# A change to a kernel

A Trainium2 kernel in Tile. Each change is traced through the code before it is run; then its result is given, and at the end why.

## The inputs

From the reference program:

~~~python
D_MODEL = 2048
BATCH = 1
SEQ = 256
DEPTH = 2
N_A_LAYERS = DEPTH // 2
N_B_LAYERS = DEPTH - N_A_LAYERS
CHUNK = 128
A_EXPAND = 2
A_WIDTH = A_EXPAND * D_MODEL
A_GROUPS = 8
A_GROUP_DIM = A_WIDTH // A_GROUPS
B_HEADS = 16
B_HEAD_DIM = D_MODEL // B_HEADS
B_WIDTH = B_HEADS * B_HEAD_DIM
Q_BLOCK = 128
DN_ALPHA = (2.0 * DEPTH) ** 0.25
DN_BETA = (8.0 * DEPTH) ** -0.25
LN_EPS = 1e-5
kernel_name = "yoco_gmlp_stickbreaking_deepnorm"
_drawn_inputs = setup_inputs
def setup_inputs(seed: int = 0) -> dict:
    key = jax.random.key(seed)
    ks = jax.random.split(key, 16)
    f32 = jnp.float32
    x = jax.random.normal(ks[0], (BATCH, SEQ, D_MODEL), f32)
    a_w_in = jax.random.normal(ks[1], (N_A_LAYERS, D_MODEL, 3 * A_WIDTH), f32) * D_MODEL ** -0.5
    a_b_in = 0.02 * jax.random.normal(ks[2], (N_A_LAYERS, 3 * A_WIDTH), f32)
    a_vln_g = 1.0 + 0.02 * jax.random.normal(ks[3], (N_A_LAYERS, A_WIDTH), f32)
    a_vln_b = 0.02 * jax.random.normal(ks[4], (N_A_LAYERS, A_WIDTH), f32)
    a_w_s = jax.random.normal(ks[5], (N_A_LAYERS, A_GROUPS, CHUNK, CHUNK), f32) * CHUNK ** -0.5
    a_b_s = 1.0 + 0.02 * jax.random.normal(ks[6], (N_A_LAYERS, A_GROUPS, CHUNK), f32)
    a_w_out = jax.random.normal(ks[7], (N_A_LAYERS, A_WIDTH, D_MODEL), f32) * (A_WIDTH ** -0.5 * DN_BETA)
    kv_w = jax.random.normal(ks[8], (D_MODEL, 2 * B_WIDTH), f32) * D_MODEL ** -0.5
    b_w_in = jax.random.normal(ks[9], (N_B_LAYERS, D_MODEL, 2 * B_WIDTH), f32) * D_MODEL ** -0.5
    b_w_out = jax.random.normal(ks[10], (N_B_LAYERS, B_WIDTH, D_MODEL), f32) * (B_WIDTH ** -0.5 * DN_BETA)
    ln_g = 1.0 + 0.02 * jax.random.normal(ks[11], (DEPTH, D_MODEL), f32)
    ln_b = 0.02 * jax.random.normal(ks[12], (DEPTH, D_MODEL), f32)
    return {"x": x, "a_w_in": a_w_in, "a_b_in": a_b_in, "a_vln_g": a_vln_g, "a_vln_b": a_vln_b,
            "a_w_s": a_w_s, "a_b_s": a_b_s, "a_w_out": a_w_out, "kv_w": kv_w,
            "b_w_in": b_w_in, "b_w_out": b_w_out, "ln_g": ln_g, "ln_b": ln_b}
def setup_inputs(seed=0):
    import zlib
    import numpy as np
    out = dict(_drawn_inputs(seed))
    spreads = {}
    factors = {'a_b_in': 8.0, 'a_vln_g': 8.0, 'a_vln_b': 8.0, 'a_b_s': 8.0}
    for name, (base, spread) in spreads.items():
        noise = np.random.default_rng([zlib.crc32(name.encode()), seed]).standard_normal(out[name].shape)
        drawn = base * np.exp(spread * noise) if base else spread * noise
        out[name] = __import__('jax').numpy.asarray(drawn.astype(out[name].dtype))
    for name, factor in factors.items():
        out[name] = (out[name] * factor).astype(out[name].dtype)
    return out
~~~

## The kernel

This version passes the check below.

~~~python
from contextlib import ExitStack
import concourse.bass as bass
import concourse.tile as tile
from concourse import mybir
from concourse.masks import make_identity
from concourse._compat import with_exitstack
F32 = mybir.dt.float32
F32R = mybir.dt.float32r
AF = mybir.ActivationFunctionType
ALU = mybir.AluOpType
PSUM = bass.MemoryType.PSUM
P = 128
D = 2048
S = 256
NTOK = S // P
AW = 4096
G = 8
NT = 512
KD = D // P
KA = AW // P
HEADS = 16
HPT = NT // P
ALPHA = 4.0 ** 0.25
EPS = 1e-5
SCALE = float(P) ** -0.5
CK = 2
WB = 5
TAIL = 7
WARM = 8
@with_exitstack
def trunk_kernel(ctx, tc, x, xT, w_in, b_in, vln_g, vln_b, w_sT, b_sT, w_out, kv_w, bw_in, bw_out, ln_g, ln_b, out):
    nc = tc.nc
    const = ctx.enter_context(tc.tile_pool(name="const", bufs=1))
    wraw = ctx.enter_context(tc.tile_pool(name="wraw", bufs=5))
    wspl = ctx.enter_context(tc.tile_pool(name="wspl", bufs=WB))
    big = ctx.enter_context(tc.tile_pool(name="big", bufs=20))
    bcp = ctx.enter_context(tc.tile_pool(name="bcp", bufs=3))
    small = ctx.enter_context(tc.tile_pool(name="small", bufs=4))
    ps_acc = ctx.enter_context(tc.tile_pool(name="ps_acc", bufs=4, space=PSUM))
    ps_aux = ctx.enter_context(tc.tile_pool(name="ps_aux", bufs=4, space=PSUM))
    uid = [0]
    def nm(s):
        uid[0] += 1
        return f"{s}_{uid[0]}"
    def big_tile(shape, dt, s):
        return big.tile(shape, dt, tag="big", name=nm(s))
    def aux(s):
        return ps_aux.tile([P, NT], F32, tag="aux", name=nm(s))
    def bcast(row, q=nc.gpsimd):
        t = bcp.tile([P, NT], F32, tag="bc", name=nm("bc"))
        q.dma_start(t, row.partition_broadcast(P))
        return t
    def split(hi, lo, src):
        nc.scalar.copy(hi, src)
        nc.vector.tensor_tensor(out=lo, in0=src, in1=hi.bitcast(F32), op=ALU.subtract)
    def mm3(acc, ah, al, bh, bl, start, stop, **kw):
        nc.tensor.matmul(acc, lhsT=ah, rhs=bh, start=start, stop=False, **kw)
        nc.tensor.matmul(acc, lhsT=ah, rhs=bl, start=False, stop=False, **kw)
        nc.tensor.matmul(acc, lhsT=al, rhs=bh, start=False, stop=stop, **kw)
    ident = const.tile([P, P], F32, name="ident")
    make_identity(nc, ident)
    zrow = big_tile([P, NT], F32, "zrow")
    nc.vector.memset(zrow, 0.0)
    eps_t = const.tile([P, 1], F32, name="eps_t")
    nc.vector.memset(eps_t, EPS)
    lut = small.tile([P, 1], F32, tag="lut", name="lut", bufs=1)
    nc.scalar.activation(lut, eps_t, AF.Gelu_apprx_tanh)
    wz = big_tile([P, NT], F32R, "wz")
    nc.vector.tensor_copy(wz, zrow)
    warm = aux("warm")
    for i in range(WARM):
        nc.tensor.matmul(warm, lhsT=wz[:, 0:P], rhs=wz, start=(i == 0), stop=(i == WARM - 1))
    xTh = const.tile([P, KD, S], F32R, name="xTh")
    xTl = const.tile([P, KD, S], F32R, name="xTl")
    def load_chunk(wv, c, col0, spill=False, ahead=None):
        r = wraw.tile([P, CK, NT], F32, tag="raw", name=nm("raw"))
        src = wv[:, c * CK : (c + 1) * CK, col0 : col0 + NT]
        if not ahead:
            nc.sync.dma_start(r, src)
        if spill:
            wh, wl = big_tile([P, CK, NT], F32R, "wh"), big_tile([P, CK, NT], F32R, "wl")
        else:
            wh = wspl.tile([P, CK, NT], F32R, tag="wh", name=nm("wh"))
            wl = wspl.tile([P, CK, NT], F32R, tag="wl", name=nm("wl"))
        if ahead:
            for j in range(CK):
                ahead(j - CK)
                nc.sync.dma_start(r[:, j, :], src[:, j, :])
                split(wh[:, j, :], wl[:, j, :], r[:, j, :])
        else:
            split(wh, wl, r)
        return wh, wl
    def gemm(w, col0, nk, stat, evac, tail=0, head=0, ahead=None, halves=False):
        accs = [ps_acc.tile([P, NT], F32, tag="acc", name=nm("acc")) for _ in range(NTOK)]
        wv = w.rearrange("(k p) n -> p k n", p=P)
        nch = nk // CK
        wh, wl = [None] * nch, [None] * nch
        def load(c):
            halve = halves and c == 0
            if ahead and not halve:
                ahead(c)
            wh[c], wl[c] = load_chunk(wv, c, col0, spill=nch - tail <= c < nch - WB, ahead=ahead if halve else None)
        def use(c, toks):
            for j in range(CK):
                k = c * CK + j
                sh, sl = stat(k)
                for tok in toks:
                    ts = slice(tok * P, (tok + 1) * P)
                    mm3(accs[tok], sh[:, ts], sl[:, ts], wh[c][:, j, :], wl[c][:, j, :],
                        start=(k == 0), stop=(k == nk - 1))
        both = list(range(NTOK))
        for c in range(head):
            load(c)
            use(c, [0])
        for c in range(head):
            use(c, [1])
        for c in range(head, nch - tail):
            load(c)
            use(c, both)
        for c in range(nch - tail, nch):
            load(c)
            use(c, [0])
        if tail:
            evac(0, accs[0])
            for c in range(nch - tail, nch):
                use(c, [1])
            evac(1, accs[1])
        else:
            for tok in both:
                evac(tok, accs[tok])
    def rsqrt_var(mv, s):
        ve = small.tile([P, 1], F32, tag="ve", name=nm("ve"))
        nc.vector.tensor_scalar(out=ve, in0=mv[:, 1:2], scalar1=EPS, scalar2=None, op0=ALU.add)
        sd = small.tile([P, 1], F32, tag="sd", name=nm("sd"))
        nc.scalar.activation(sd, ve, AF.Sqrt)
        y0 = small.tile([P, 1], F32, tag="y0", name=nm("y0"))
        nc.vector.reciprocal(y0, sd)
        t = small.tile([P, 1], F32, tag="nt", name=nm("nt"))
        nc.vector.tensor_scalar(out=t, in0=y0, scalar1=y0, scalar2=ve, op0=ALU.mult, op1=ALU.mult)
        t2 = small.tile([P, 1], F32, tag="nt2", name=nm("nt2"))
        nc.vector.tensor_scalar(out=t2, in0=t, scalar1=-0.5, scalar2=1.5, op0=ALU.mult, op1=ALU.add)
        y1 = small.tile([P, 1], F32, tag="y1", name=nm(s))
        nc.vector.tensor_tensor(out=y1, in0=y0, in1=t2, op=ALU.mult)
        return y1
    def aggregate(stats, s):
        mv = small.tile([P, 2], F32, tag="mv", name=nm("mv"))
        nc.vector.bn_aggr(mv, stats)
        return mv, rsqrt_var(mv, s)
    def ln_apply(dst, src, mv, rstd, g, b):
        nc.vector.scalar_tensor_tensor(out=dst, in0=src, scalar=mv[:, 0:1], in1=g, op0=ALU.subtract, op1=ALU.mult)
        nc.vector.scalar_tensor_tensor(out=dst, in0=dst, scalar=rstd, in1=b, op0=ALU.mult, op1=ALU.add)
    xTv = xT.rearrange("(k p) t -> p k t", p=P)
    def load_xT(a, b, q):
        xr = big_tile([P, b - a, S], F32, "xTr")
        q.dma_start(xr, xTv[:, a:b, :])
        for i in range(a, b, 2):
            e = min(i + 2, b)
            split(xTh[:, i:e, :], xTl[:, i:e, :], xr[:, i - a : e - a, :])
    def xstat(k):
        return xTh[:, k, :], xTl[:, k, :]
    def x_ahead(c):
        if c < 0:
            load_xT(c + CK, c + CK + 1, nc.scalar)
        else:
            load_xT(c * CK, (c + 1) * CK, nc.sync)
    vt = []
    vstats = const.tile([P, NTOK, G, 6], F32, name="vstats")
    for n in range(G):
        v = big_tile([P, NTOK, NT], F32, "v")
        vt.append(v)
        bias = []
        def ahead(c, n=n, bias=bias):
            if n == 0:
                x_ahead(c)
            if c == 5:
                bias.append(bcast(b_in[AW + n * NT : AW + (n + 1) * NT], nc.sync))
        def evac_v(tok, acc, v=v, bias=bias, n=n):
            nc.vector.tensor_tensor(out=v[:, tok, :], in0=acc, in1=bias[0], op=ALU.add)
            nc.scalar.activation(v[:, tok, :], v[:, tok, :], AF.Gelu_apprx_tanh)
            nc.vector.bn_stats(vstats[:, tok, n, :], v[:, tok, :])
        gemm(w_in, AW + n * NT, KD, xstat, evac_v, ahead=ahead, halves=n == 0)
    wsh = big_tile([P, G, P], F32R, "wsh")
    wsl = big_tile([P, G, P], F32R, "wsl")
    wsr = big_tile([P, G, P], F32, "wsr")
    nc.sync.dma_start(wsr, w_sT.rearrange("g s t -> s g t"))
    nc.gpsimd.affine_select(out=wsr, in_=wsr, pattern=[[0, G], [1, P]], base=0, channel_multiplier=-1,
                            compare_op=ALU.is_ge, fill=0.0)
    split(wsh, wsl, wsr)
    bs = const.tile([P, G], F32, name="bs")
    nc.sync.dma_start(bs, b_sT)
    vmv, vrs = [], []
    for tok in range(NTOK):
        m, r = aggregate(vstats[:, tok, :, :], f"vrs{tok}")
        m2 = const.tile([P, 2], F32, name=f"vmv{tok}")
        r2 = const.tile([P, 1], F32, name=f"vrstd{tok}")
        nc.vector.tensor_copy(m2, m)
        nc.vector.tensor_copy(r2, r)
        vmv.append(m2)
        vrs.append(r2)
    zTh, zTl = [], []
    for n in range(G):
        gam = bcast(vln_g[n * NT : (n + 1) * NT])
        bet = bcast(vln_b[n * NT : (n + 1) * NT])
        v = vt[n]
        vh = big_tile([P, NTOK, NT], F32R, "vh")
        vl = big_tile([P, NTOK, NT], F32R, "vl")
        for tok in range(NTOK):
            ln_apply(v[:, tok, :], v[:, tok, :], vmv[tok], vrs[tok], gam, bet)
            split(vh[:, tok, :], vl[:, tok, :], v[:, tok, :])
        u = big_tile([P, NTOK, NT], F32, "u")
        ubias = bcast(b_in[n * NT : (n + 1) * NT])
        def evac_u(tok, acc, u=u, bias=ubias, vh=vh, vl=vl, n=n):
            nc.vector.tensor_tensor(out=u[:, tok, :], in0=acc, in1=bias, op=ALU.add)
            nc.scalar.activation(u[:, tok, :], u[:, tok, :], AF.Gelu_apprx_tanh)
            mp = aux("mix")
            mm3(mp, wsh[:, n, :], wsl[:, n, :], vh[:, tok, :], vl[:, tok, :], True, True)
            nc.vector.scalar_tensor_tensor(out=u[:, tok, :], in0=mp, scalar=bs[:, n : n + 1], in1=u[:, tok, :],
                                           op0=ALU.add, op1=ALU.mult)
        gemm(w_in, n * NT, KD, xstat, evac_u)
        gt = big_tile([P, NTOK, NT], F32, "g")
        gbias = bcast(b_in[2 * AW + n * NT : 2 * AW + (n + 1) * NT])
        def evac_g(tok, acc, gt=gt, bias=gbias, u=u):
            nc.vector.tensor_tensor(out=gt[:, tok, :], in0=acc, in1=bias, op=ALU.add)
            nc.scalar.activation(gt[:, tok, :], gt[:, tok, :], AF.Silu)
            nc.vector.tensor_tensor(out=gt[:, tok, :], in0=gt[:, tok, :], in1=u[:, tok, :], op=ALU.mult)
        gemm(w_in, 2 * AW + n * NT, KD, xstat, evac_g)
        zh = big_tile([P, HPT, S], F32R, "zh")
        zl = big_tile([P, HPT, S], F32R, "zl")
        zTh.append(zh)
        zTl.append(zl)
        for half in range(2):
            tp = aux("ztp")
            for kk in range(2):
                for tok in range(NTOK):
                    c = (2 * half + kk) * P
                    nc.tensor.transpose(out=tp[:, (kk * NTOK + tok) * P : (kk * NTOK + tok + 1) * P],
                                        in_=gt[:, tok, c : c + P], identity=ident)
            hs = slice(2 * half, 2 * half + 2)
            split(zh[:, hs, :], zl[:, hs, :], tp.rearrange("p (k t) -> p k t", k=2))
    def residual_gemm(w, nk, stat, rt, layer, finish):
        stats = [small.tile([P, 4, 6], F32, tag=f"st{tok}", name=nm("st"), bufs=1) for tok in range(NTOK)]
        gb = []
        for n in range(4):
            last = n == 3
            def evac(tok, acc, n=n, last=last):
                r = rt[n][:, tok, :]
                with tc.high_priority():
                    nc.vector.scalar_tensor_tensor(out=r, in0=r, scalar=ALPHA, in1=acc, op0=ALU.mult, op1=ALU.add)
                    nc.vector.bn_stats(stats[tok][:, n, :], r)
                    if last:
                        mv, rstd = aggregate(stats[tok], "lrs")
                        finish(tok, mv, rstd, gb)
            if last:
                for m in range(4):
                    cs = slice(m * NT, (m + 1) * NT)
                    lt = big_tile([P, 2, NT], F32, "lgb")
                    g, b = lt[:, 0, :], lt[:, 1, :]
                    nc.gpsimd.dma_start(g, ln_g[layer, cs].partition_broadcast(P))
                    nc.gpsimd.dma_start(b, ln_b[layer, cs].partition_broadcast(P))
                    gb.append((g, b))
            gemm(w, n * NT, nk, stat, evac, tail=TAIL if last else 0)
    xv = x.rearrange("(c p) n -> p c n", p=P)
    rt = []
    for n in range(4):
        r = big_tile([P, NTOK, NT], F32, "r")
        nc.gpsimd.dma_start(r, xv[:, :, n * NT : (n + 1) * NT])
        rt.append(r)
    def finish1(tok, mv, rstd, gb):
        for m in range(4):
            g, b = gb[m]
            r = rt[m][:, tok, :]
            ln_apply(r, r, mv, rstd, g, b)
            tp = aux("xtp")
            for kk in range(4):
                nc.tensor.transpose(out=tp[:, kk * P : (kk + 1) * P], in_=r[:, kk * P : (kk + 1) * P], identity=ident)
            ks, ts = slice(4 * m, 4 * m + 4), slice(tok * P, (tok + 1) * P)
            split(xTh[:, ks, ts], xTl[:, ks, ts], tp.rearrange("p (k t) -> p k t", k=4))
    def zstat(k):
        return zTh[k // HPT][:, k % HPT, :], zTl[k // HPT][:, k % HPT, :]
    residual_gemm(w_out, KA, zstat, rt, 0, finish1)
    ntri = const.tile([P, P], F32R, name="ntri")
    nones = const.tile([P, P], F32R, name="nones")
    tri_f = small.tile([P, P], F32, tag="trif", name="tri_f", bufs=1)
    nc.vector.memset(tri_f, -1.0)
    nc.vector.tensor_copy(nones, tri_f)
    nc.gpsimd.affine_select(out=tri_f, in_=tri_f, pattern=[[-1, P]], base=0, channel_multiplier=1,
                            compare_op=ALU.is_ge, fill=0.0)
    nc.vector.tensor_copy(ntri, tri_f)
    att = ctx.enter_context(tc.tile_pool(name="att", bufs=1))
    SC = S + P
    zero = att.tile([P, P], F32, name="zero")
    nc.vector.memset(zero, 0.0)
    def padded(s):
        t = att.tile([P, NT], F32R, name=s)
        nc.vector.tensor_copy(t[:, 0:P], zero)
        return t
    sps = [(padded(f"sph{i}"), padded(f"spl{i}")) for i in range(2)]
    wts = [(padded(f"wth{i}"), padded(f"wtl{i}")) for i in range(HPT)]
    def scratch(s):
        return bcp.tile([P, NT], F32, tag="bc", name=nm(s))
    def diag(t):
        d = t[:, 0:S].rearrange("p (c w) -> p c w", w=P)
        nc.gpsimd.affine_select(out=d, in_=d, pattern=[[0, 2], [1, P]], base=-1, channel_multiplier=-1,
                                compare_op=ALU.is_ge, fill=0.0)
    kw = dict(skip_group_check=True)
    def gemm_T(w, col0, evac):
        accs = [ps_acc.tile([P, NT], F32, tag="acc", name=nm("acc")) for _ in range(2)]
        wv = w.rearrange("(k p) n -> p k n", p=P)
        for c in range(KD // CK):
            wh, wl = load_chunk(wv, c, col0)
            for i in range(HPT):
                o = accs[i // 2][:, (i % 2) * S : (i % 2 + 1) * S]
                for j in range(CK):
                    k = c * CK + j
                    cs = slice(i * P, (i + 1) * P)
                    mm3(o, wh[:, j, cs], wl[:, j, cs], xTh[:, k, :], xTl[:, k, :],
                        start=(k == 0 and i % 2 == 0), stop=(k == KD - 1), **kw)
        for i in range(2):
            evac(slice(2 * i, 2 * i + 2), accs[i].rearrange("p (h t) -> p h t", h=2))
    def scores(h, qT, kT):
        (qh, ql), (kh, kl) = qT, kT
        zp = aux("zp")
        mm3(zp[:, 0:S], kh[:, h, P:S], kl[:, h, P:S], qh[:, h, :], ql[:, h, :], True, False, **kw)
        mm3(zp[:, S : 2 * S], kh[:, h, 0:P], kl[:, h, 0:P], qh[:, h, :], ql[:, h, :], False, False, **kw)
        z = zp[:, P:NT]
        sp = scratch("sp")[:, 0:SC]
        nc.scalar.activation(sp, z, AF.Abs)
        nc.scalar.activation(sp, sp, AF.Exp, scale=-1.0)
        nc.scalar.activation(sp, sp, AF.Ln, bias=1.0)
        nc.vector.scalar_tensor_tensor(out=sp, in0=z, scalar=0.0, in1=sp, op0=ALU.max, op1=ALU.add)
        diag(sp)
        sph, spl = sps[h % 2]
        split(sph[:, P:NT], spl[:, P:NT], sp)
        for s_ in (sph, spl):
            nc.tensor.matmul(z, lhsT=ntri, rhs=s_[:, P:NT], start=False, stop=False, **kw)
        for s_ in (sph, spl):
            nc.tensor.matmul(zp[:, S : 2 * S], lhsT=nones, rhs=s_[:, 0:S], start=False, stop=s_ is spl, **kw)
        w = scratch("w")[:, 0:SC]
        nc.scalar.activation(w, z, AF.Exp)
        diag(w)
        wh, wl = wts[h]
        split(wh[:, P:NT], wl[:, P:NT], w)
    def weighted(i, v, sg, z2h, z2l):
        vh, vl = v
        op = aux("op")
        for hh in range(2):
            h = 2 * i + hh
            wh, wl = wts[h]
            hs = slice(h * P, (h + 1) * P)
            o = op[:, hh * S : (hh + 1) * S]
            mm3(o, vh[:, 0, hs], vl[:, 0, hs], wh[:, S:NT], wl[:, S:NT], hh == 0, False, **kw)
            mm3(o, vh[:, 1, hs], vl[:, 1, hs], wh[:, 0:S], wl[:, 0:S], False, hh == 1, **kw)
        z2 = scratch("z2").rearrange("p (h t) -> p h t", h=2)
        i2 = slice(2 * i, 2 * i + 2)
        nc.vector.tensor_tensor(out=z2, in0=op.rearrange("p (h t) -> p h t", h=2), in1=sg[:, i2, :], op=ALU.mult)
        split(z2h[:, i2, :], z2l[:, i2, :], z2)
    z2s = []
    for j in range(4):
        v = big_tile([P, NTOK, NT], F32R, "avh"), big_tile([P, NTOK, NT], F32R, "avl")
        gemm(kv_w, D + j * NT, KD, xstat, lambda tok, acc, v=v: split(v[0][:, tok, :], v[1][:, tok, :], acc),
             head=WB if j == 0 else 0)
        kT = big_tile([P, HPT, S], F32R, "kTh"), big_tile([P, HPT, S], F32R, "kTl")
        gemm_T(kv_w, j * NT, lambda i, acc, kT=kT: split(kT[0][:, i, :], kT[1][:, i, :], acc))
        qT = big_tile([P, HPT, S], F32R, "qTh"), big_tile([P, HPT, S], F32R, "qTl")
        def evac_q(i, acc, qT=qT):
            h, l = qT[0][:, i, :], qT[1][:, i, :]
            nc.scalar.mul(h, acc, SCALE)
            nc.vector.scalar_tensor_tensor(out=l, in0=acc, scalar=SCALE, in1=h.bitcast(F32), op0=ALU.mult, op1=ALU.subtract)
        gemm_T(bw_in, j * NT, evac_q)
        for h in range(HPT):
            scores(h, qT, kT)
        sg = big_tile([P, HPT, S], F32, "sg")
        gemm_T(bw_in, D + j * NT, lambda i, acc, sg=sg: nc.scalar.activation(sg[:, i, :], acc, AF.Silu))
        z2h, z2l = big_tile([P, HPT, S], F32R, "z2h"), big_tile([P, HPT, S], F32R, "z2l")
        z2s.append((z2h, z2l))
        for i in range(HPT // 2):
            weighted(i, v, sg, z2h, z2l)
    def z2stat(k):
        h, l = z2s[k // HPT]
        return h[:, k % HPT, :], l[:, k % HPT, :]
    ov = out.rearrange("(c p) n -> p c n", p=P)
    def finish2(tok, mv, rstd, gb):
        for m in range(4):
            g, b = gb[m]
            r = rt[m][:, tok, :]
            ln_apply(r, r, mv, rstd, g, b)
            nc.sync.dma_start(ov[:, tok, m * NT : (m + 1) * NT], r)
    residual_gemm(bw_out, KD, z2stat, rt, 1, finish2)
_INS = ["x", "xT", "w_in", "b_in", "vln_g", "vln_b", "w_sT", "b_sT", "w_out", "kv_w", "bw_in", "bw_out", "ln_g", "ln_b"]
def kernel(x, a_w_in, a_b_in, a_vln_g, a_vln_b, a_w_s, a_b_s, a_w_out, kv_w, b_w_in, b_w_out, ln_g, ln_b):
    import numpy as np
    import concourse.bacc as bacc
    from concourse.bass_utils import run_bass_kernel_spmd
    c = np.ascontiguousarray
    x = np.asarray(x)
    arrays = {
        "x": c(x[0]),
        "xT": c(x[0].T),
        "w_in": c(a_w_in[0]),
        "b_in": c(a_b_in[0]),
        "vln_g": c(a_vln_g[0]),
        "vln_b": c(a_vln_b[0]),
        "w_sT": c(np.asarray(a_w_s)[0].transpose(0, 2, 1)),
        "b_sT": c(np.asarray(a_b_s)[0].T),
        "w_out": c(a_w_out[0]),
        "kv_w": c(kv_w),
        "bw_in": c(b_w_in[0]),
        "bw_out": c(b_w_out[0]),
        "ln_g": c(ln_g),
        "ln_b": c(ln_b),
    }
    nc = bacc.Bacc("TRN2", target_bir_lowering=False, num_devices=1)
    args = [nc.dram_tensor(f"in_{n}", arrays[n].shape, mybir.dt.from_np(arrays[n].dtype), kind="ExternalInput").ap()
            for n in _INS]
    args.append(nc.dram_tensor("out_0", (S, D), F32, kind="ExternalOutput").ap())
    with tile.TileContext(nc, schedule_with_timeline_sim=True) as tc:
        trunk_kernel(tc, *args)
    r = run_bass_kernel_spmd(nc, [{f"in_{n}": arrays[n] for n in _INS}], core_ids=[0])
    return r.results[0]["out_0"].reshape(1, S, D)
~~~

## The check

Each version is built for the chip and then run in the instruction-level simulator with its race detector on. The run must end, and the outputs must be finite and agree with the reference within bounds. A version can fail by a data race, a semaphore race, a deadlock, NaN or inf, wrong values, a read of memory that it has not written, or a refusal by the build. The simulator fills memory that was never written with NaN and refuses most reads of bytes that still belong to an earlier tile. Tile gives a tile its slot at its first write; tiles of one tag take their slots in the order in which the code first writes them, while other ready work may be reordered; a deadlock over slots is found when the kernel is built. The race detector takes semaphore waits and drains, with what follows from them, as order. Queue order serves between TensorE's matmuls and transposes, except in the row-tile case below; on another engine it does not order a compute instruction's write after an earlier compute instruction's read, whatever the distance. It also counts as data races, when nothing orders them, two engines on one PSUM bank and 32-partition quadrant, reads included; two matmuls from different row tiles of one tiling mode into one bank and quadrant; and two Pool instructions in which different Q7 cores both read or both write the same 16 partitions, the cores being counted from each operand's start partition. A wait on an engine's compute instruction covers its earlier compute instructions. Most reads of SBUF or PSUM bytes last written under another tensor's name are refused, padding included.

## Change 1, to the kernel above

~~~diff
--- before.py
+++ after.py
@@ -25,15 +25,19 @@
 SCALE = float(P) ** -0.5
 CK = 2
 WB = 5
+HPINS = {6: (0, 1)}
 TAIL = 7
-WARM = 8
+HEAD = 7
+ACT_M = (1, 3)
+PINS = {4: (0, 1), 5: (2, 3)}
+WARM = 7
 @with_exitstack
-def trunk_kernel(ctx, tc, x, xT, w_in, b_in, vln_g, vln_b, w_sT, b_sT, w_out, kv_w, bw_in, bw_out, ln_g, ln_b, out):
+def trunk_kernel(ctx, tc, x, xT, w_in, b_in, vln_g, vln_b, w_sT, b_sT, w_out, kv_w, bw_in, bw_out, ln_g, ln_b, ln_gT, ln_bT, out):
     nc = tc.nc
     const = ctx.enter_context(tc.tile_pool(name="const", bufs=1))
     wraw = ctx.enter_context(tc.tile_pool(name="wraw", bufs=5))
     wspl = ctx.enter_context(tc.tile_pool(name="wspl", bufs=WB))
-    big = ctx.enter_context(tc.tile_pool(name="big", bufs=20))
+    big = ctx.enter_context(tc.tile_pool(name="big", bufs=26))
     bcp = ctx.enter_context(tc.tile_pool(name="bcp", bufs=3))
     small = ctx.enter_context(tc.tile_pool(name="small", bufs=4))
     ps_acc = ctx.enter_context(tc.tile_pool(name="ps_acc", bufs=4, space=PSUM))
@@ -54,9 +58,10 @@
         nc.scalar.copy(hi, src)
         nc.vector.tensor_tensor(out=lo, in0=src, in1=hi.bitcast(F32), op=ALU.subtract)
     def mm3(acc, ah, al, bh, bl, start, stop, **kw):
-        nc.tensor.matmul(acc, lhsT=ah, rhs=bh, start=start, stop=False, **kw)
+        first = nc.tensor.matmul(acc, lhsT=ah, rhs=bh, start=start, stop=False, **kw)
         nc.tensor.matmul(acc, lhsT=ah, rhs=bl, start=False, stop=False, **kw)
         nc.tensor.matmul(acc, lhsT=al, rhs=bh, start=False, stop=stop, **kw)
+        return first
     ident = const.tile([P, P], F32, name="ident")
     make_identity(nc, ident)
     zrow = big_tile([P, NT], F32, "zrow")
@@ -90,8 +95,9 @@
         else:
             split(wh, wl, r)
         return wh, wl
-    def gemm(w, col0, nk, stat, evac, tail=0, head=0, ahead=None, halves=False):
-        accs = [ps_acc.tile([P, NT], F32, tag="acc", name=nm("acc")) for _ in range(NTOK)]
+    def gemm(w, col0, nk, stat, evac, tail=0, head=0, ahead=None, halves=False, cuts=1, after=None):
+        w_ = NT // cuts
+        accs = [ps_acc.tile([P, w_ if tok else NT], F32, tag="acc", name=nm("acc")) for tok in range(NTOK)]
         wv = w.rearrange("(k p) n -> p k n", p=P)
         nch = nk // CK
         wh, wl = [None] * nch, [None] * nch
@@ -99,19 +105,32 @@
             halve = halves and c == 0
             if ahead and not halve:
                 ahead(c)
-            wh[c], wl[c] = load_chunk(wv, c, col0, spill=nch - tail <= c < nch - WB, ahead=ahead if halve else None)
-        def use(c, toks):
+            wh[c], wl[c] = load_chunk(wv, c, col0, spill=nch - tail <= c < nch - WB or c < head - WB, ahead=ahead if halve else None)
+        full = [(slice(0, NT), accs[0])], [(slice(0, w_), accs[1])]
+        for i in range(1, cuts):
+            full[1].append((slice(i * w_, (i + 1) * w_), ps_aux.tile([P, w_], F32, tag="aux", name=nm("acc"))))
+        def use(c, toks, pieces=full):
+            first = None
             for j in range(CK):
                 k = c * CK + j
                 sh, sl = stat(k)
                 for tok in toks:
                     ts = slice(tok * P, (tok + 1) * P)
-                    mm3(accs[tok], sh[:, ts], sl[:, ts], wh[c][:, j, :], wl[c][:, j, :],
-                        start=(k == 0), stop=(k == nk - 1))
+                    for cs, acc in pieces[tok]:
+                        m = mm3(acc, sh[:, ts], sl[:, ts], wh[c][:, j, cs], wl[c][:, j, cs],
+                                start=(k == 0), stop=(k == nk - 1))
+                        first = first or m
+            return first
         both = list(range(NTOK))
         for c in range(head):
-            load(c)
-            use(c, [0])
+            if c < head - WB:
+                load(c)
+            else:
+                with tc.issue_after(after[0][0] if c < 6 else after[1][0]):
+                    load(c)
+            first = use(c, [0])
+            for m in HPINS.get(c, ()):
+                order(after[1][1][m], first)
         for c in range(head):
             use(c, [1])
         for c in range(head, nch - tail):
@@ -121,31 +140,41 @@
             load(c)
             use(c, [0])
         if tail:
-            evac(0, accs[0])
-            for c in range(nch - tail, nch):
-                use(c, [1])
-            evac(1, accs[1])
+            pins = evac(0, accs[0]) or {}
+            for cs, acc in full[1]:
+                for c in range(nch - tail, nch):
+                    first = use(c, [1], (None, [(cs, acc)]))
+                    for t in pins.get(c - (nch - tail), ()):
+                        order(t, first)
+                evac(1, acc, cs)
         else:
             for tok in both:
                 evac(tok, accs[tok])
-    def rsqrt_var(mv, s):
+    def order(*ins):
+        for a, b in zip(ins, ins[1:]):
+            tc.add_manual_dep(b.ins, a.ins.name,
+                              mybir.DependencyInfo(mybir.DependencyClass.NoSync, mybir.DependencyReason.DATA),
+                              reason="issue order")
+    def rsqrt_var(mv, s, fill=None):
         ve = small.tile([P, 1], F32, tag="ve", name=nm("ve"))
         nc.vector.tensor_scalar(out=ve, in0=mv[:, 1:2], scalar1=EPS, scalar2=None, op0=ALU.add)
         sd = small.tile([P, 1], F32, tag="sd", name=nm("sd"))
         nc.scalar.activation(sd, ve, AF.Sqrt)
         y0 = small.tile([P, 1], F32, tag="y0", name=nm("y0"))
-        nc.vector.reciprocal(y0, sd)
+        filler = fill() if fill else None
+        chain = [nc.vector.reciprocal(y0, sd)]
         t = small.tile([P, 1], F32, tag="nt", name=nm("nt"))
-        nc.vector.tensor_scalar(out=t, in0=y0, scalar1=y0, scalar2=ve, op0=ALU.mult, op1=ALU.mult)
+        chain.append(nc.vector.tensor_scalar(out=t, in0=y0, scalar1=y0, scalar2=ve, op0=ALU.mult, op1=ALU.mult))
         t2 = small.tile([P, 1], F32, tag="nt2", name=nm("nt2"))
-        nc.vector.tensor_scalar(out=t2, in0=t, scalar1=-0.5, scalar2=1.5, op0=ALU.mult, op1=ALU.add)
+        chain.append(nc.vector.tensor_scalar(out=t2, in0=t, scalar1=-0.5, scalar2=1.5, op0=ALU.mult, op1=ALU.add))
         y1 = small.tile([P, 1], F32, tag="y1", name=nm(s))
-        nc.vector.tensor_tensor(out=y1, in0=y0, in1=t2, op=ALU.mult)
-        return y1
-    def aggregate(stats, s):
+        chain.append(nc.vector.tensor_tensor(out=y1, in0=y0, in1=t2, op=ALU.mult))
+        order(*([filler] if filler else []), *chain)
+        return y1, chain[-1]
+    def aggregate(stats, s, fill=None):
         mv = small.tile([P, 2], F32, tag="mv", name=nm("mv"))
         nc.vector.bn_aggr(mv, stats)
-        return mv, rsqrt_var(mv, s)
+        return mv, *rsqrt_var(mv, s, fill and (lambda: fill(mv)))
     def ln_apply(dst, src, mv, rstd, g, b):
         nc.vector.scalar_tensor_tensor(out=dst, in0=src, scalar=mv[:, 0:1], in1=g, op0=ALU.subtract, op1=ALU.mult)
         nc.vector.scalar_tensor_tensor(out=dst, in0=dst, scalar=rstd, in1=b, op0=ALU.mult, op1=ALU.add)
@@ -190,7 +219,7 @@
     nc.sync.dma_start(bs, b_sT)
     vmv, vrs = [], []
     for tok in range(NTOK):
-        m, r = aggregate(vstats[:, tok, :, :], f"vrs{tok}")
+        m, r, _ = aggregate(vstats[:, tok, :, :], f"vrs{tok}")
         m2 = const.tile([P, 2], F32, name=f"vmv{tok}")
         r2 = const.tile([P, 1], F32, name=f"vrstd{tok}")
         nc.vector.tensor_copy(m2, m)
@@ -237,19 +266,24 @@
                                         in_=gt[:, tok, c : c + P], identity=ident)
             hs = slice(2 * half, 2 * half + 2)
             split(zh[:, hs, :], zl[:, hs, :], tp.rearrange("p (k t) -> p k t", k=2))
-    def residual_gemm(w, nk, stat, rt, layer, finish):
-        stats = [small.tile([P, 4, 6], F32, tag=f"st{tok}", name=nm("st"), bufs=1) for tok in range(NTOK)]
+    def residual_gemm(w, nk, stat, rt, layer, finish, fill=None, cuts=1):
+        groups = 3 + cuts
+        stats = [small.tile([P, groups, 6], F32, tag=f"st{tok}{cuts}", name=nm("st"), bufs=1) for tok in range(NTOK)]
         gb = []
         for n in range(4):
             last = n == 3
-            def evac(tok, acc, n=n, last=last):
-                r = rt[n][:, tok, :]
+            def evac(tok, acc, cs=slice(0, NT), n=n, last=last):
+                r = rt[n][:, tok, cs]
                 with tc.high_priority():
                     nc.vector.scalar_tensor_tensor(out=r, in0=r, scalar=ALPHA, in1=acc, op0=ALU.mult, op1=ALU.add)
-                    nc.vector.bn_stats(stats[tok][:, n, :], r)
-                    if last:
-                        mv, rstd = aggregate(stats[tok], "lrs")
-                        finish(tok, mv, rstd, gb)
+                    if last and cuts > 1 and tok == 0:
+                        for i in range(cuts):
+                            nc.vector.bn_stats(stats[tok][:, n + i, :], rt[n][:, tok, i * NT // cuts : (i + 1) * NT // cuts])
+                    else:
+                        nc.vector.bn_stats(stats[tok][:, n + cs.start * cuts // NT, :], r)
+                    if last and cs.stop == NT:
+                        mv, rstd, ins = aggregate(stats[tok], "lrs", fill and (lambda mv: fill(tok, mv, gb)))
+                        return finish(tok, mv, rstd, gb, ins)
             if last:
                 for m in range(4):
                     cs = slice(m * NT, (m + 1) * NT)
@@ -258,26 +292,52 @@
                     nc.gpsimd.dma_start(g, ln_g[layer, cs].partition_broadcast(P))
                     nc.gpsimd.dma_start(b, ln_b[layer, cs].partition_broadcast(P))
                     gb.append((g, b))
-            gemm(w, n * NT, nk, stat, evac, tail=TAIL if last else 0)
+            gemm(w, n * NT, nk, stat, evac, tail=TAIL if last else 0, cuts=cuts if last else 1)
+        return gb
     xv = x.rearrange("(c p) n -> p c n", p=P)
     rt = []
     for n in range(4):
         r = big_tile([P, NTOK, NT], F32, "r")
         nc.gpsimd.dma_start(r, xv[:, :, n * NT : (n + 1) * NT])
         rt.append(r)
-    def finish1(tok, mv, rstd, gb):
+    gT = const.tile([P, KD], F32, name="gT")
+    bT = const.tile([P, KD], F32, name="bT")
+    nc.gpsimd.dma_start(gT, ln_gT)
+    nc.gpsimd.dma_start(bT, ln_bT)
+    anchor = []
+    def fill1(tok, mv, gb):
+        r = rt[0][:, tok, :]
+        return nc.vector.scalar_tensor_tensor(out=r, in0=r, scalar=mv[:, 0:1], in1=gb[0][0], op0=ALU.subtract, op1=ALU.mult)
+    def finish1(tok, mv, rstd, gb, ins):
+        last = []
+        anchor.append((ins.ins, last))
         for m in range(4):
+            r = rt[m][:, tok, :]
             g, b = gb[m]
-            r = rt[m][:, tok, :]
-            ln_apply(r, r, mv, rstd, g, b)
+            with tc.issue_after(ins.ins):
+                if m in ACT_M:
+                    nc.vector.tensor_scalar(out=r, in0=r, scalar1=mv[:, 0:1], scalar2=rstd, op0=ALU.subtract, op1=ALU.mult)
+                else:
+                    if m:
+                        nc.vector.scalar_tensor_tensor(out=r, in0=r, scalar=mv[:, 0:1], in1=g, op0=ALU.subtract, op1=ALU.mult)
+                    nc.vector.scalar_tensor_tensor(out=r, in0=r, scalar=rstd, in1=b, op0=ALU.mult, op1=ALU.add)
             tp = aux("xtp")
             for kk in range(4):
-                nc.tensor.transpose(out=tp[:, kk * P : (kk + 1) * P], in_=r[:, kk * P : (kk + 1) * P], identity=ident)
+                c = slice(kk * P, (kk + 1) * P)
+                t = nc.tensor.transpose(out=tp[:, c], in_=r[:, c], identity=ident)
+            last.append(t)
+            if m in ACT_M:
+                xf = bcp.tile([P, NT], F32, tag="bc", name=nm("xf"))
+                for kk in range(4):
+                    c, k = slice(kk * P, (kk + 1) * P), 4 * m + kk
+                    nc.scalar.activation(xf[:, c], tp[:, c], AF.Identity, scale=gT[:, k : k + 1], bias=bT[:, k : k + 1])
+                tp = xf
             ks, ts = slice(4 * m, 4 * m + 4), slice(tok * P, (tok + 1) * P)
             split(xTh[:, ks, ts], xTl[:, ks, ts], tp.rearrange("p (k t) -> p k t", k=4))
+        return {c: [last[m] for m in ms] for c, ms in PINS.items()}
     def zstat(k):
         return zTh[k // HPT][:, k % HPT, :], zTl[k // HPT][:, k % HPT, :]
-    residual_gemm(w_out, KA, zstat, rt, 0, finish1)
+    gb0 = residual_gemm(w_out, KA, zstat, rt, 0, finish1, fill=fill1)
     ntri = const.tile([P, P], F32R, name="ntri")
     nones = const.tile([P, P], F32R, name="nones")
     tri_f = small.tile([P, P], F32, tag="trif", name="tri_f", bufs=1)
@@ -288,14 +348,13 @@
     nc.vector.tensor_copy(ntri, tri_f)
     att = ctx.enter_context(tc.tile_pool(name="att", bufs=1))
     SC = S + P
-    zero = att.tile([P, P], F32, name="zero")
+    zero = att.tile([P, 2, P], F32, name="zero")
     nc.vector.memset(zero, 0.0)
     def padded(s):
-        t = att.tile([P, NT], F32R, name=s)
-        nc.vector.tensor_copy(t[:, 0:P], zero)
-        return t
-    sps = [(padded(f"sph{i}"), padded(f"spl{i}")) for i in range(2)]
-    wts = [(padded(f"wth{i}"), padded(f"wtl{i}")) for i in range(HPT)]
+        t = big_tile([P, 2, NT], F32R, s)
+        nc.vector.tensor_copy(t[:, :, 0:P], zero)
+        return t[:, 0, :], t[:, 1, :]
+    sps, wts = [], []
     def scratch(s):
         return bcp.tile([P, NT], F32, tag="bc", name=nm(s))
     def diag(t):
@@ -358,7 +417,10 @@
     for j in range(4):
         v = big_tile([P, NTOK, NT], F32R, "avh"), big_tile([P, NTOK, NT], F32R, "avl")
         gemm(kv_w, D + j * NT, KD, xstat, lambda tok, acc, v=v: split(v[0][:, tok, :], v[1][:, tok, :], acc),
-             head=WB if j == 0 else 0)
+             head=HEAD if j == 0 else 0, after=anchor)
+        if j == 0:
+            sps += [padded("sp_hl") for _ in range(2)]
+            wts += [padded("wt_hl") for _ in range(HPT)]
         kT = big_tile([P, HPT, S], F32R, "kTh"), big_tile([P, HPT, S], F32R, "kTl")
         gemm_T(kv_w, j * NT, lambda i, acc, kT=kT: split(kT[0][:, i, :], kT[1][:, i, :], acc))
         qT = big_tile([P, HPT, S], F32R, "qTh"), big_tile([P, HPT, S], F32R, "qTl")
@@ -367,6 +429,11 @@
             nc.scalar.mul(h, acc, SCALE)
             nc.vector.scalar_tensor_tensor(out=l, in0=acc, scalar=SCALE, in1=h.bitcast(F32), op0=ALU.mult, op1=ALU.subtract)
         gemm_T(bw_in, j * NT, evac_q)
+        if j == 0:
+            for m in ACT_M:
+                (g, b), r = gb0[m], rt[m]
+                for t, op in ((g, ALU.mult), (b, ALU.add)):
+                    nc.vector.tensor_tensor(out=r, in0=r, in1=t.unsqueeze(1).to_broadcast([P, NTOK, NT]), op=op)
         for h in range(HPT):
             scores(h, qT, kT)
         sg = big_tile([P, HPT, S], F32, "sg")
@@ -379,14 +446,20 @@
         h, l = z2s[k // HPT]
         return h[:, k % HPT, :], l[:, k % HPT, :]
     ov = out.rearrange("(c p) n -> p c n", p=P)
-    def finish2(tok, mv, rstd, gb):
-        for m in range(4):
-            g, b = gb[m]
-            r = rt[m][:, tok, :]
-            ln_apply(r, r, mv, rstd, g, b)
-            nc.sync.dma_start(ov[:, tok, m * NT : (m + 1) * NT], r)
-    residual_gemm(bw_out, KD, z2stat, rt, 1, finish2)
-_INS = ["x", "xT", "w_in", "b_in", "vln_g", "vln_b", "w_sT", "b_sT", "w_out", "kv_w", "bw_in", "bw_out", "ln_g", "ln_b"]
+    def fill2(tok, mv, gb):
+        r = rt[0][:, tok, :]
+        return nc.vector.scalar_tensor_tensor(out=r, in0=r, scalar=mv[:, 0:1], in1=gb[0][0], op0=ALU.subtract, op1=ALU.mult)
+    def finish2(tok, mv, rstd, gb, ins):
+        with tc.issue_after(ins.ins):
+            for m in range(4):
+                g, b = gb[m]
+                r = rt[m][:, tok, :]
+                if m:
+                    nc.vector.scalar_tensor_tensor(out=r, in0=r, scalar=mv[:, 0:1], in1=g, op0=ALU.subtract, op1=ALU.mult)
+                nc.vector.scalar_tensor_tensor(out=r, in0=r, scalar=rstd, in1=b, op0=ALU.mult, op1=ALU.add)
+                nc.sync.dma_start(ov[:, tok, m * NT : (m + 1) * NT], r)
+    residual_gemm(bw_out, KD, z2stat, rt, 1, finish2, fill=fill2, cuts=2)
+_INS = ["x", "xT", "w_in", "b_in", "vln_g", "vln_b", "w_sT", "b_sT", "w_out", "kv_w", "bw_in", "bw_out", "ln_g", "ln_b", "ln_gT", "ln_bT"]
 def kernel(x, a_w_in, a_b_in, a_vln_g, a_vln_b, a_w_s, a_b_s, a_w_out, kv_w, b_w_in, b_w_out, ln_g, ln_b):
     import numpy as np
     import concourse.bacc as bacc
@@ -408,6 +481,8 @@
         "bw_out": c(b_w_out[0]),
         "ln_g": c(ln_g),
         "ln_b": c(ln_b),
+        "ln_gT": c(np.asarray(ln_g)[0].reshape(KD, P).T),
+        "ln_bT": c(np.asarray(ln_b)[0].reshape(KD, P).T),
     }
     nc = bacc.Bacc("TRN2", target_bir_lowering=False, num_devices=1)
     args = [nc.dram_tensor(f"in_{n}", arrays[n].shape, mybir.dt.from_np(arrays[n].dtype), kind="ExternalInput").ap()
~~~

### Trace

1. The hunks, in the diff's order.
   - Constants: `HEAD = 7`, `HPINS`, `PINS`, `ACT_M`, and `WARM = 7`.
   - Inputs `ln_gT` and `ln_bT` are added, and `big` goes from 20 to 26 slots.
   - `mm3` returns its first matmul.
   - `gemm` gains `cuts`, `after`, head spilling and pins. Its extra accumulator has tag `aux`.
   - `order` is new, `rsqrt_var` takes a `fill`, and `aggregate` returns three values.
   - `residual_gemm` uses 3 + cuts statistics groups and new `st` tags.
   - `finish1` sends m = 1 and 3 through `tensor_scalar`, then a ScalarE Identity on the transpose. `rt[1]` and `rt[3]` get gamma and beta later.
   - `padded` tiles move from `att` to `big`.
   - `finish2` uses `fill2` and cuts=2.

2. SBUF total in bytes per partition, rounding each tile to 32.
   - `big`: the largest tile is 2·512·4 = 4096, and 26 of them make 106496.
   - `wraw` is 20480, `wspl` is 2·5·4096 = 40960, and `bcp` is 6144.
   - `const`: 32768 for xTh and xTl, 512 ident, 32 eps, 384 vstats, 32 bs, 128 for vmv and vrstd, 1024 for ntri and nones, 128 for gT and bT. That is 35008.
   - `small`: seven tags of four slots at 32 make 896, plus 32 lut, 512 trif, 2·96 and 2·128 for statistics. That is 1888.
   - `att`: the [P,2,P] zero is 1024.
   - The sum is 212000. The Trainium skill's SBUF page gives 224 − 16 = 208 KiB, or about 212,800 bytes in use, so about 800 bytes remain. The earlier version sums to 211104. Any small builder constants outside the pools are not printed. On the printed tiles it fits.

3. PSUM: four `acc` and four `aux` slots make eight banks. A [P,256] tile still takes a bank. With cuts=2, the two token-1 pieces are `accs[1]` and one `aux` tile, in separate banks. Each starts at k=0 and stops at k=15, so neither start clears the other.

4. Can the 26 `big` slots deadlock in the first residual GEMM? Sixteen z tiles and four r tiles hold 20, and four `lgb` tiles make 24. Its tail spills chunks 9 and 10, four tiles, two more than remain. Chunks 0 and 1 use z0 for both tokens and release two slots; by chunk 7, z0 to z3 are gone. At the tail the live set is z4 to z7 (8), r (4), lgb (4), and spill (4), 20 in all. The next GEMM's chunks 0 and 1 need four more, giving 24. No first write waits for a later user.

5. The head of `kv_w`, j=0, has nch=8. c < 2 spills to `big`, and c=2..6 fills exactly five `wspl` slots per tag. Token 1 is then consumed for c=0..6, and c=7 reuses the slot of c=2, whose two uses precede it. Its wspl slots for c=2..6 come free as the preceding tail finishes token 1, which needs no new head chunk.

6. Late attention: r 4, padded 6, z2 8, v 2, k 2, q 2, and sg 1 make 25 at j=3. At j=0, r 4, up to four gb tiles, padded 6, v/k/q 6, sg 1, and z2 2 make 23. The gb tiles with m=1 and 3 are read before `scores`, so they are released. The second residual has z2 8, r 4, lgb 4, and spilled chunks 1 and 2 (4), making 20. It closes.

7. Do the manual edges form a cycle? `order(a, b)` records `add_manual_dep(b.ins, a.ins.name)`, meant to put b behind a. The chain filler, reciprocal, t, t2, y1 follows the data direction. `PINS` places tail chunks 13 and 14 of token 1 behind token 0's transposes m=0,1 and m=2,3. Those need token 0's statistics, gb DMAs and four aux banks, none from token 1's tail. `HPINS` puts head chunk 6, token 0, behind token 1's transposes 0 and 1. These need token 1's finished accumulation, traced earlier. The forward edges are acyclic.

8. `issue_after(after[0][0])` covers c=2..5 and `after[1][0]` covers c=6. `anchor` has two entries by then, tokens 0 and 1. The edges bind the VectorE subtracts to an earlier VectorE y1. The aux banks for token 1's transposes are released by splits or Identity reads, which do not need those PE uses.

9. NoSync edges carry no semaphore. Does any data order rest on them? The filler writes `rt[0][:, tok, :]`, and its later multiply-add reads the same tile, so Tile adds the wait. The y chain also has real tile reads. Nothing relies on issue order alone.

10. Values for m=1: r becomes (r − mean)·rstd. Transposed block kk has feature 128·(4m+kk)+p on partition p. `reshape(KD, P).T` gives gT[p,k] = ln_g[128k+p], with k=4m+kk, so blocks 4..7 match; m=3 uses 12..15. The Identity result covers all 512 columns of `xf` before `split` reads them. For m=0 the filler has done subtract and gamma, hence `if m`; m=2 does both instructions.

11. Does the residual miss gamma and beta? For j=0 the loop multiplies `rt[1]` and `rt[3]` by g, then adds b, over both tokens. Transposes read r earlier, so this is a tracked write after read. Layer 1's residual comes later. Each factor is applied once.

12. Statistics with cuts=2: groups 0..2 cover 512 elements. Token 0 writes groups 3 and 4 from its two halves. Token 1 writes 3 + 0 and 3 + 256·2//512 = 4. All five are written before `bn_aggr`. Groups of unequal length require aggregation by count; the six-field record's layout is unprinted, and the Trainium skill does not say. Only `cs.stop == NT` aggregates, once per token.

13. Operand legality and first writes: Identity reads PSUM and writes fp32 SBUF with [P,1] scale and bias. The two scalars of `tensor_scalar` share fp32. Each padded tile gets [:, :, 0:128] from the memset `zero`; `split` writes 128:512 before any matmul reads 0:256. GpSimd receives no PSUM operand. Bank access by PE and then ScalarE on `tp` is serialized by Tile.

14. Python details: `order` is bound before any GEMM call. `finish2` returns None, turned into `{}`. `_INS` order matches the signature with `out` last. These close.

15. No certain fault emerged. The riskiest new access is the shared `big` ring with padded and spilled tiles, closed by the z0 to z3 releases and the peak of 25. Remaining doubts are the margin of about 800 bytes and unequal-count aggregation. The forecast is a pass.

Verdict before the run: it passes the check (chance of passing: 85 in 100).

### Result

The version passed the check.

## Why change 1 passed

A near version read memory that it had not written, or went out of bounds:

~~~text
RuntimeError: Attempt to read data for psum tensor acc_1543_9660 (id: 155) accessed memory that's potentially conflicting with
  - acc_1470_9035 (line 366, id: 145)
~~~

From that version to this one:

~~~diff
--- before.py
+++ after.py
@@ -26,5 +26,5 @@
 CK = 2
 WB = 5
-HPINS = {6:(0,)}
+HPINS = {6: (0, 1)}
 TAIL = 7
 HEAD = 7
@@ -97,5 +97,6 @@
         return wh, wl
     def gemm(w, col0, nk, stat, evac, tail=0, head=0, ahead=None, halves=False, cuts=1, after=None):
-        accs = [ps_acc.tile([P, NT], F32, tag="acc", name=nm("acc")) for _ in range(NTOK)]
+        w_ = NT // cuts
+        accs = [ps_acc.tile([P, w_ if tok else NT], F32, tag="acc", name=nm("acc")) for tok in range(NTOK)]
         wv = w.rearrange("(k p) n -> p k n", p=P)
         nch = nk // CK
@@ -106,8 +107,7 @@
                 ahead(c)
             wh[c], wl[c] = load_chunk(wv, c, col0, spill=nch - tail <= c < nch - WB or c < head - WB, ahead=ahead if halve else None)
-        full = [(slice(0, NT), accs[0])], [(slice(0, NT), accs[1])]
-        if cuts > 1:
-            w_ = NT // cuts
-            full = full[0], [(slice(i * w_, (i + 1) * w_), (aux("acc") if i else accs[1])[:, 0:w_]) for i in range(cuts)]
+        full = [(slice(0, NT), accs[0])], [(slice(0, w_), accs[1])]
+        for i in range(1, cuts):
+            full[1].append((slice(i * w_, (i + 1) * w_), ps_aux.tile([P, w_], F32, tag="aux", name=nm("acc"))))
         def use(c, toks, pieces=full):
             first = None
@@ -127,5 +127,5 @@
                 load(c)
             else:
-                with tc.issue_after(after[0][0] if c < 5 else after[1][0]):
+                with tc.issue_after(after[0][0] if c < 6 else after[1][0]):
                     load(c)
             first = use(c, [0])
@@ -293,5 +293,5 @@
                     nc.gpsimd.dma_start(b, ln_b[layer, cs].partition_broadcast(P))
                     gb.append((g, b))
-            gemm(w, n * NT, nk, stat, evac, tail=TAIL if last else 0, cuts=cuts)
+            gemm(w, n * NT, nk, stat, evac, tail=TAIL if last else 0, cuts=cuts if last else 1)
         return gb
     xv = x.rearrange("(c p) n -> p c n", p=P)
~~~

The easiest place to break is the read of token 1's accumulator in the second residual GEMM, called with `cuts=2`. In the three output tiles before the last, `tail` is 0, so `evac(tok, accs[tok])` reads all 512 columns of `accs[1]`. The matmuls must therefore have written all of them. `cuts=cuts if last else 1` ensures this: there `w_` is 512 and `full[1]` holds one full piece.

The near version passed `cuts=cuts` for every tile. Its list wrote only `accs[1][:, 0:w_]`, columns 0 to 255, and sent the other half to an `aux` tile that the tail-less branch never evacuates. The full-width read then covered 256 columns whose bytes belonged to the slot's earlier tile. That matches the message: a read of `acc_1543_9660` conflicting with `acc_1470_9035`. The pair is likely such a token-1 accumulator and its slot's predecessor.

In the last tile both halves are evacuated, through `evac(1, acc, cs)`. The rule, from the message and the check, is that most reads of bytes last written under another tensor's name are refused, as this one was.

On a chip. No chip run of this version is shown, and a pass in the simulator leaves that open.

The trace in hindsight. Step 3 came nearest: it gave the cut accumulators separate banks and correct starts, but did not ask which of the four GEMMs receive `cuts=2` or whether `evac` reads what was written. Steps 12 and 14 did not ask it either, and step 15 ranked the `big` ring first. Recounting gives 212000 bytes with about 800 left in step 2, and 25, 23 and 20 tiles in step 6, as written. The pass settles both stated doubts for the checker: the space fitted, and aggregation of 512- and 256-element groups agreed with the reference. Step 12 rested on an unprinted record layout, step 2 on unprinted builder constants.

To carry over. When an accumulator is split into pieces by an option, check for every call and branch that the evacuation reads exactly the columns the matmuls wrote, including calls that take the branch without the split evacuation.
